# A change to a kernel

A Trainium2 kernel in raw Bass. Each change is traced through the code before it is run; then its result is given, and at the end why.

## The inputs

From the reference program:

~~~python
D_MODEL = 2048
BATCH = 1
SEQ = 256
DEPTH = 2
CHUNK = 64
N_MIXERS = 4
HEAD_DIM = 128
MIX_HEADS = D_MODEL // HEAD_DIM
DIFF_QK_DIM = HEAD_DIM // 2
Q_BLOCK = 128
N_BUCKETS = 32
BUCKET_MAX_DIST = 128
GMLP_WIDTH = D_MODEL
GMLP_BLOCK = 128
GMLP_GROUPS = MIX_HEADS
SWA_WINDOW = 128
SWA_WINDOW_CHUNKS = SWA_WINDOW // CHUNK
SWA_KV_HEADS = MIX_HEADS // 4
SSM_WIDTH = D_MODEL // 2
SSM_GROUP = 16
SSM_GROUPS = SSM_WIDTH // SSM_GROUP
SSM_STATE = 64
MEM_LEN = 256
MEM_HEADS = 4
MEM_WIDTH = MEM_HEADS * HEAD_DIM
FFN_HIDDEN = ((8 * D_MODEL // 3 + 255) // 256) * 256
A_PROJ = 2 * MIX_HEADS * 2 * DIFF_QK_DIM + MIX_HEADS * HEAD_DIM
A_OUT = MIX_HEADS * HEAD_DIM
B_PROJ = 2 * GMLP_WIDTH
B_OUT = GMLP_WIDTH
C_PROJ = (MIX_HEADS + 2 * SWA_KV_HEADS) * HEAD_DIM
C_OUT = MIX_HEADS * HEAD_DIM
D_PROJ = SSM_WIDTH
D_OUT = SSM_WIDTH
EPS = 1e-6
kernel_name = 'hybrid_chunk_causal_trunk'
~~~

The reference program's inputs, by name, type and shape:

~~~text
x: float32 [1, 256, 2048]
mem: float32 [1, 256, 2048]
rel_bias: float32 [32, 16]
norm_mix_g: float32 [2, 2048]
norm_mem_g: float32 [2, 2048]
norm_ffn_g: float32 [2, 2048]
mem_w_kv: float32 [2, 2048, 1024]
mem_q_norm_g: float32 [2, 128]
mem_k_norm_g: float32 [2, 128]
ffn_w_gate: float32 [2, 2048, 5632]
ffn_w_up: float32 [2, 2048, 5632]
ffn_w_down: float32 [2, 5632, 2048]
a_w_in: float32 [1, 2048, 6656]
a_w_out: float32 [1, 2560, 2048]
a_q_norm_g: float32 [1, 64]
a_k_norm_g: float32 [1, 64]
a_lambda_q1: float32 [1, 64]
a_lambda_k1: float32 [1, 64]
a_lambda_q2: float32 [1, 64]
a_lambda_k2: float32 [1, 64]
a_subln_g: float32 [1, 128]
b_w_in: float32 [1, 2048, 4608]
b_w_out: float32 [1, 2560, 2048]
b_ln_g: float32 [1, 2048]
b_ln_b: float32 [1, 2048]
b_w_s: float32 [1, 16, 128, 128]
b_b_s: float32 [1, 16, 128]
c_w_in: float32 [0, 2048, 3584]
c_w_out: float32 [0, 2560, 2048]
c_q_norm_g: float32 [0, 128]
c_k_norm_g: float32 [0, 128]
c_sinks: float32 [0, 16]
d_w_in: float32 [0, 2048, 1536]
d_w_out: float32 [0, 1536, 2048]
d_lambda_re: float32 [0, 64, 64]
d_lambda_im: float32 [0, 64, 64]
d_log_dt: float32 [0, 64]
d_B_re: float32 [0, 64, 64, 16]
d_B_im: float32 [0, 64, 64, 16]
d_C_re: float32 [0, 64, 16, 64]
d_C_im: float32 [0, 64, 16, 64]
d_D: float32 [0, 64, 16]
d_glu_w: float32 [0, 1024, 2048]
d_glu_b: float32 [0, 2048]
~~~

## The kernel

This version passes the check below. Parts that the changes do not touch are left out, as marked.

~~~python
import collections
import math
from contextlib import ExitStack
import numpy as np
import concourse.bass as bass
from concourse import mybir
F32 = mybir.dt.float32
F32R = mybir.dt.float32r
ALU = mybir.AluOpType
ACT = mybir.ActivationFunctionType
AX = mybir.AxisListType
P = 128
D = 2048
SEQ = 256
TOK = SEQ // P
MEM = 256
BLOCK = 512
KT = D // P
HEADS = 16
HD = 128
QK = 64
MEM_HEADS = 4
FFN = 5632
FT = FFN // P
OT = (D + MEM_HEADS * HD) // P
CHUNK_KT = 2
RING = 4
QT = D // BLOCK
HPB = BLOCK // HD
# ... lines 30 to 36 left out
IN_CHUNKS = KT // CHUNK_KT
OUT_CHUNKS = OT // CHUNK_KT
DOWN_CHUNKS = FT // CHUNK_KT
PAIRS = FFN // BLOCK
# ... lines 41 to 62 left out
END_SUM_T = (END_SUM[1] + 1, END_SUM[1] + 3)
AHEAD = 3
HOOK = 4
# ... lines 66 to 94 stand in the diff
    return KEPT_AT[layer].index(at - after) + layer * len(KEPT_AT[0])
MIX_PLACE = {2: 2, 4: 0, 6: 1, 3: 3}
MIX_ORDER = ((2, 4, 3, 6), (2, 4, 6))
MIX_SPLIT = ((4, 3, 6, 2), (4, 6, 2))
# ... lines 99 to 101 left out
PAIR_CHUNKS = 2 * IN_CHUNKS
TAIL_UNITS = 4
DOWN = (Plan(DOWN_CHUNKS, (4, 6, 8, 11, 13, 15, 18, 20)), Plan(DOWN_CHUNKS, (5, 7, 10, 12, 15, 17), TAIL_UNITS))
OUT = (Plan(OUT_CHUNKS, (5, 8)), Plan(OUT_CHUNKS, (5, 8)))
# ... lines 106 to 108 left out
MIX_MAKE, MIX_HIGH, MIX_LOW = 6, 5, 4
GATE_UP_HIGH, GATE_UP_LOW = ((1, 3, 6, 8), (4, 7, 9)), ((2, 4, 7, 9), (5, 8, 10))
# ... lines 111 to 124 left out
def unit_steps(at, count, every, transpose_at, output_at):
    def unit(offset):
# ... lines 127 to 151 left out
class Tally:
    def __init__(self):
        self.n = collections.Counter()
    def add(self, name, by=1):
        self.n[name] += by
    def at(self, name, more=0):
        return self.n[name] + more
def trunk(nc, x, mem, rel_bias, norm_mix_g, norm_mem_g, norm_ffn_g, mem_w_kv, mem_q_norm_g,
# ... lines 160 to 163 left out
    with ctx:
        sem = lambda name: ctx.enter_context(nc.semaphore(name))
        sb = lambda name, shape, dt=F32: ctx.enter_context(nc.sbuf_tensor(name, shape, dt))
# ... lines 167 to 266 left out
        aT_lo = sb("aT_lo", [P, FT, SEQ], F32R)
        aT_hi = sb("aT_hi", [P, FT, SEQ], F32R)
        def four_tiles(tensor, k):
            return tensor[:, k:k + 2 * HPB, :].rearrange("p (s a) q -> p s (a q)", a=2)
        gate_up_sums = [(four_tiles(aT_hi, k), four_tiles(aT_lo, k), sum_raw[i])
                        for i, k in enumerate((FT - 2 * HPB, FT - 4 * HPB))]
        gate_up_sums.append((x_hi[:, :, :], x_lo[:, :, :], x_raw))
# ... lines 274 to 294 stand in the diff
                     for plan, other in zip(DOWN, (in_stream[0], in_hidden))]
        out_sums = [(out_hi[i][:, :, :], out_lo[i][:, :, :], out_raw[i]) for i in range(2)]
        out_sets = [[out_sums[i % 2] for i in range(len(plan.sevens))] for plan in OUT]
        raw_tiles = raw[:, :, :, :].rearrange("p r a n -> p (r a) n")
        oT_lo = aT_lo[:, 0:OT, :]
        oT_hi = aT_hi[:, FT - OT:FT, :]
        xqT = (xq_a, xq_b)
        e_diff = e_buf[:, :, :, :].rearrange("p u c k -> p (u c k)")[:, 0:2 * DIFF_WIDTH].rearrange("p (i k) -> p i k", i=2)
        mem_T = ((aT_hi[:, 0:KT, :], aT_lo[:, OT:OT + KT, :]),
                 (aT_hi[:, FT - OT:FT - OT + KT, :], aT_lo[:, 0:KT, :]))
# ... lines 305 to 340 left out
        step = sem("step")
# ... lines 342 to 359 left out
        sums_used = sem("sums_used")
# ... lines 361 to 368 left out
        x_spilled = sem("x_spilled")
# ... lines 370 to 380 left out
        def wait(engine, sem, value):
            if value > 0:
                engine.wait_ge(sem, value)
# ... lines 384 to 408 left out
        def layer_steps(layer, b, cross_step, diff_step):
            if b in ((2, 3), (3, 4))[layer]:
                return (lambda c: cross_step(IN_CHUNKS * (b - 2 - layer) + c)) if cross_step else None, CROSS_HOOK
            if layer == 0 and b >= 4:
                group, third = divmod(b - 4, 3)
                return (lambda c: diff_step(group, IN_CHUNKS * third + c)), DIFF_HOOKS[third]
# ... lines 415 to 422 left out
        DOWN_LAST = ("stream", 2 * QT - 1)
        kept_uses, uses = [], 0
# ... lines 425 to 433 stand in the diff
        @block.sync
        def _(sp):
            tally = Tally()
            def load(w, k0, first_col):
                ring_turn, slot = ring_place(tally)
                if ring_turn > 0:
                    sp.wait_ge(chunk_split, tally.at("chunk", 1 - RING))
                sp.dma_start(raw[:, slot], w[:, k0:k0 + CHUNK_KT, first_col:first_col + BLOCK]
                             ).then_inc(raw_loaded[slot], 16)
                tally.add("chunk")
            def ktiles(w):
                return w.rearrange("(k p) n -> p k n", p=P)
            def load_block(w, b, chunks, steps=None):
                for c in chunks:
                    load(ktiles(w), c * CHUNK_KT, b * BLOCK)
                    if steps is not None:
                        steps(c)
            x_t = x[0].rearrange("(t p) n -> p t n", p=P)
            def kept_transfers(layer, at):
                for i, (after, w) in enumerate(zip(KEPT_LOADS, (ffn_w_gate, ffn_w_up))):
                    n = kept_step(layer, at, after)
                    if n is not None:
                        if i == 0 and n == 0:
                            sp.wait_ge(pow_asked, GIVEN[N_MIX0])
                        elif i == 0 and n == len(KEPT_AT[0]):
                            sp.wait_ge(x_spilled, 16 * 2 * QT)
# ... lines 460 to 466 stand in the diff
                    stored = (high_stored, low_stored)[half]
                    for i, after in enumerate(places):
                        n = kept_step(layer, at, after)
                        if n is not None:
                            sp.wait_ge(ready, n + 1)
                            part = slice(2 * i, 2 * i + 2)
                            sp.dma_start(kept_dram[n, half, :, part, :], tile[:, part, :].bitcast(F32)).then_inc(stored, 16)
                if 0 <= at - X_AGAIN[layer] < QT:
                    j = at - X_AGAIN[layer]
                    for stored in (high_stored, low_stored):
                        sp.wait_ge(stored, 32 * sum(len(steps) for steps in KEPT_AT[:layer + 1]))
                    if layer == 0:
                        sp.dma_start(x_res[:, :, columns(j)], x_t[:, :, columns(j)]).then_inc(x_loaded[j], 16)
# ... lines 480 to 489 stand in the diff
                    half, tile = divmod(i, 4)
                    sp.dma_start((x_hi, x_lo)[half][:, tile, :].bitcast(F32), kept_dram[n, half, :, tile, :]).then_inc(kept_fetched, 16)
            mem_t = mem[0].rearrange("(t p) n -> p t n", p=P)
            def load_memory(i):
                part = slice(i * CHUNK_KT * P, (i + 1) * CHUNK_KT * P)
                sp.dma_start(side[:, :, part], mem_t[:, :, part]).then_inc(mem_loaded[i], 16)
# ... lines 496 to 505 left out
            for i in range(2):
                part = slice(i * QK, (i + 1) * QK)
                sp.dma_start(table[ROW_AQ:ROW_AQ + 1, part], a_q_norm_g).then_inc(table_loaded, 16)
                sp.dma_start(table[ROW_AK:ROW_AK + 1, part], a_k_norm_g).then_inc(table_loaded, 16)
# ... lines 510 to 538 left out
        def _(pe):
# ... lines 540 to 543 left out
            def product(side_T, outs, c, order, first, last_one, ready=(), token_first=False):
                hi, lo = side_T
                _, slot = ring_place(tally)
                pe.wait_ge(chunk_split, tally.at("chunk", 1))
                if c in ready:
                    pe.wait_ge(T_free, tally.at("t"))
                steps = [(a, t) for a in range(CHUNK_KT) for t in range(TOK)]
# ... lines 551 to 564 left out
            def memory_product(c):
# ... lines 566 to 569 left out
                def high_low(side, weights, i):
                    part = slice(i * width, (i + 1) * width)
# ... lines 572 to 580 left out
                for i in range(parts):
                    if i < parts - 1:
                        pe.wait_ge(first_hi, 1)
                    else:
                        pe.wait_ge(hi_ready, tally.at("chunk", 1))
# ... lines 586 to 589 left out
                pe.wait_ge(chunk_split, tally.at("chunk", 1))
# ... lines 591 to 594 left out
            def transpose4(tile, loaded=None):
# ... lines 596 to 600 left out
                wait(pe, T_free, tally.at("t"))
                wait(pe, s_free, asked["diff_scores"])
                wait(pe, exp_done, asked["cross_scores"])
                wait(pe, at_copied, asked["transposed"])
# ... lines 605 to 613 left out
            def spatial_weights(j):
                pe.wait_ge(ws_loaded, 16)
                wait(pe, T_free, tally.at("t"))
                wait(pe, exp_done, asked["cross_scores"])
                wait(pe, at_copied, asked["transposed"])
# ... lines 619 to 640 left out
            def mix(j):
# ... lines 642 to 645 left out
                wait(pe, T_free, tally.at("t"))
# ... lines 647 to 672 left out
            def seven_first(side_T, unit, adds, sums, first, last_one):
                hi, lo = side_T
                _, slot = ring_place(tally)
                pe.wait_ge(chunk_split, tally.at("chunk", 1))
# ... lines 677 to 681 left out
            def seven_second(side_T, unit, place, weights, adds, sums, first, last_one, kept=False):
                hi, lo = side_T
                _, slot = ring_place(tally)
                pe.wait_ge(chunk_split, tally.at("chunk", 1))
# ... lines 686 to 690 left out
                if kept:
                    tally.add("kept")
                    pe.wait_ge(kept_fetched, 16 * len(KEPT_FETCHES) * tally.at("kept"))
                else:
                    tally.add("made")
                    pe.wait_ge(sums_split, tally.at("made"))
# ... lines 697 to 702 left out
                last.then_inc(sums_used, 1)
            def run_pair(pair, plan, side_T, weights, banks, events, fresh=False, end=False, order=None, split=None, extra_mix=False):
                order = order or range(plan.units)
                adds, sums = pair_banks(pair, *banks)
                wait(pe, y0_copied, tally.at("partial"))
                wait(pe, partial_made, tally.at("partial"))
                t_banks[0] = sums[2]
                for c, (u, g) in enumerate(plan.seq):
                    for event in events.get(c, ()):
                        after(*event)
                    if c in plan.first:
                        i = plan.first.index(c)
                        if split is not None:
                            pe.wait_ge(mixes_split, tally.at("mix", split.index(u) + 1))
                        elif fresh:
                            tally.add("mix", 2 if i == 1 and extra_mix else 1)
                            pe.wait_ge(mixes_split, tally.at("mix"))
                        seven_first(side_T, order[u], adds, sums, i == 0, i == len(plan.sevens) - 1)
# ... lines 721 to 727 stand in the diff
                        if plan is GATE_UP_FIRST and c == len(plan.seq) - 1:
                            tally.add("mix", len(split))
                            pe.wait_ge(mixes_split, tally.at("mix"))
                        product(side_T, (adds[g], adds[2 + g]), u, order, u == 0, u == plan.units - 1,
                                token_first=(end and c == len(plan.seq) - 1))
                t_banks[0] = T_BANKS
            def cross_scores(layer, n):
                h0, t = CROSS_UNITS[n]
                u = FIRST_UNIT[f"cross {layer}"] + n
                wait(pe, T_free, tally.at("t"))
                wait(pe, exp_done, u)
# ... lines 739 to 744 left out
            def cross_transpose(layer, n):
                u = FIRST_UNIT[f"cross {layer}"] + n
                pe.wait_ge(exp_done, u + 1)
                wait(pe, T_free, tally.at("t"))
                wait(pe, at_copied, u)
# ... lines 750 to 775 left out
            def diff_scores(n):
                wait(pe, T_free, tally.at("t"))
                wait(pe, s_free, n)
                pe.wait_ge(at_copied, FIRST_UNIT["diff"] + n)
                group = n // HPB
                for t, first, keys in DIFF_PARTS:
                    for i in range(2):
                        part = slice(i * QK, (i + 1) * QK)
# ... lines 784 to 788 left out
            def diff_transpose(n):
                u = FIRST_UNIT["diff"] + n
                pe.wait_ge(probs, n + 1)
                wait(pe, T_free, tally.at("t"))
                wait(pe, at_copied, u)
# ... lines 794 to 824 left out
            stream_T = (hT_hi, hT_lo)
# ... lines 826 to 830 left out
            def memory_piece(i):
                pe.wait_ge(mem_loaded[i], 16)
                wait(pe, T_free, i - 1)
                wait(pe, memory_kept, i - 1)
# ... lines 835 to 871 left out
            for layer, blocks in enumerate((A_BLOCKS, B_BLOCKS)):
                for b, (kind, j, _) in enumerate(blocks):
                    steps, hook = layer_steps(layer, b, lambda at: cross_step(layer, at), diff_step)
# ... lines 875 to 877 left out
                if layer == 0:
# ... lines 879 to 887 left out
                    wait(pe, s_free, HEADS)
# ... lines 889 to 899 left out
                    banks = (2 * parity[0], 2 * (parity[0] ^ 1))
                    events = {HOOK: [("stream", 3)]}
                else:
                    banks = (2 * parity[0], 2 * (parity[0] ^ 1))
                    run_pair(PAIRS + 1, OUT[0], mixer_T, out_sets[0], banks, {HOOK: [("mix", QT - 1)], HOOK + 2: [("gated", QT - 1)]},
                             fresh=True, order=OUT_ORDER)
# ... lines 906 to 915 stand in the diff
                              DOWN_DONE_T: [("collected", 0), ("stream", 2)]}
                else:
                    events = {DOWN_NEXT: [("final", 1)]}
                run_pair(PAIRS + 1, DOWN[1], hidden_T, down_sums[1], banks, events, fresh=True, end=(layer == 1))
# ... lines 920 to 922 left out
        def _(act):
            tally = Tally()
            def splits(count, tiles=CHUNK_KT):
                for _ in range(count):
                    ring_turn, slot = ring_place(tally)
                    act.wait_ge(raw_loaded[slot], ring_turn * 16 + 16)
                    if ring_turn > 0:
                        act.wait_ge(chunk_used, tally.at("chunk", 1 - RING))
                    nc.scalar.activation(w_hi[:, slot, 0:tiles], raw[:, slot, 0:tiles], ACT.Copy).then_inc(hi_ready, 1)
                    tally.add("chunk")
            def high_sums(weights):
                act.wait_ge(weights_summed, tally.at("made", 1))
                nc.scalar.activation(weights[0], weights[2][:, :, :], ACT.Copy).then_inc(sums_hi, 1)
                tally.add("made")
            def high_mix(place, made=1):
                act.wait_ge(mixes_made, tally.at("mix", made))
# ... lines 939 to 943 left out
            def block_banks():
                base = 2 * parity[0]
                parity[0] ^= 1
                act.wait_ge(chunk_used, tally.at("chunk", -AHEAD - 1))
                return base
            def scrap_free():
                wait(act, transposed, tally.at("t"))
                wait(act, sums, tally.at("sums"))
# ... lines 952 to 986 left out
            def stage1(kind, j, untransposed=0):
# ... lines 988 to 999 left out
                elif kind in ("spatial", "gated"):
                    base = block_banks()
                    if kind == "gated":
                        wait(act, y_ready, tally.at("y"))
# ... lines 1004 to 1075 left out
            def run_pair(pair, plan, weights, banks, events, mixes=None, end=False, early=(), made=None, layer=None):
                split = MIX_SPLIT[layer] if layer is not None else None
                _, sums = pair_banks(pair, *banks)
                t_banks[0] = sums[2]
                for c in range(len(plan.seq)):
                    ahead = c + AHEAD
                    if c in early:
                        for event in events.get(c, ()):
                            event()
                    if ahead in plan.second:
# ... lines 1086 to 1092 stand in the diff
                    if c not in early:
                        for event in events.get(c, ()):
                            event()
                    if mixes is not None and c in mixes:
                        i = mixes.index(c)
                        if pair < PAIRS:
                            high_mix(MIX_PLACE[split[i]], MIX_ORDER[layer].index(split[i]) + 1 - i)
                        else:
                            high_mix(i % 2, made[i] if made else 1)
                    if plan.sevens and c == plan.second[-1]:
                        act.wait_ge(chunk_used, tally.at("chunk", -RING))
                        nc.scalar.activation(partial[:, 0, :], bank[sums[0]][:, :], ACT.Copy).then_inc(y0_copied, 1)
                        tally.add("partial")
                t_banks[0] = T_BANKS
            def copy_T(u, width):
                act.wait_ge(at_done, u + 1)
                wait(act, o_done, u - 1)
                nc.scalar.activation(at_T[:, u % 2, 0:width], bank[AT_BANK][:, 0:width], ACT.Copy).then_inc(at_copied, 1)
            def cross_step(layer, at):
                s, tr, _ = cross_steps(at)
                if s is not None:
# ... lines 1114 to 1116 left out
                    wait(act, at_done, u - 1 if layer == 0 else max(u - 1, FIRST_UNIT["cross 1"]))
# ... lines 1118 to 1218 left out
            def spill(j):
                act.dma_start(x_dram[:, :, columns(j)], x_res[:, :, columns(j)]).then_inc(x_spilled, 16)
# ... lines 1221 to 1234 left out
            for layer, blocks in enumerate((A_BLOCKS, B_BLOCKS)):
                for b, (kind, j, _) in enumerate(blocks):
                    steps, hook = layer_steps(layer, b, lambda at: cross_step(layer, at), diff_step)
                    previous += outputs_due(layer, b)
                    if layer == 0 and b == 0:
                        steps = bias_in_cross
                    run_block(previous, IN_CHUNKS, steps=steps, hook=hook, kept=(layer, b * IN_CHUNKS))
                    previous = [(kind, j)]
                if layer == 0:
                    previous += [("outputs", QT - 2)]
                    run_block(previous, 2 * OUT_EARLY, hook=HOOK + 1,
                              steps=lambda at: diff_step(QT - 1, at, tail_steps), kept=(0, len(blocks) * IN_CHUNKS))
# ... lines 1247 to 1250 left out
                    banks = (2 * (parity[0] ^ 1), 2 * parity[0])
                    events = {0: [lambda: stage1("stream", 3)], HOOK: [lambda: stage2("stream", 3)]}
                else:
                    banks = (2 * (parity[0] ^ 1), 2 * parity[0])
                    mixes = [tuple(c - OUT_HIGH for c in plan.first) for plan in OUT]
                    events = {0: [lambda: stage1("gated", QT - 1)], HOOK + 2: [lambda: stage2("gated", QT - 1)]}
                    run_pair(PAIRS + 1, OUT[0], out_sets[0], banks, events, mixes[0], made=OUT_MADE[0])
# ... lines 1258 to 1261 left out
                    run_pair(PAIRS, OUT[1], out_sets[1], banks, events, mixes[1], made=OUT_MADE[1])
                    events = {1: [lambda: stage1("stream", first + 2)], 2: [lambda: stage1("stream", first + 3, untransposed=1)],
                              OUT_HOOKS[0]: [lambda: stage2("stream", first + 2)], OUT_HOOKS[1]: [lambda: stage2("stream", first + 3)]}
                def fetch(j):
                    if j == 0:
                        act.wait_ge(x_spilled, 16 * QT * (1, 3)[layer])
                        act.wait_ge(sums_used, tally.at("seven"))
# ... lines 1269 to 1280 stand in the diff
                for j, c in enumerate(FETCH):
                    events.setdefault(c, []).append(lambda j=j: fetch(j))
                run_pair(PAIRS, DOWN[0], down_sums[0], banks, events, mixes[0])
# ... lines 1284 to 1289 left out
                run_pair(PAIRS + 1, DOWN[1], down_sums[1], banks, events, mixes[1], end=(layer == 1))
# ... lines 1291 to 1297 left out
        def _(dve):
# ... lines 1299 to 1303 left out
            def splits(count, tiles=CHUNK_KT):
                for _ in range(count):
                    _, slot = ring_place(tally)
                    dve.wait_ge(hi_ready, tally.at("chunk", 1))
                    nc.vector.tensor_tensor(w_lo[:, slot, 0:tiles], raw[:, slot, 0:tiles], w_hi[:, slot, 0:tiles].bitcast(F32),
                                            ALU.subtract).then_inc(chunk_split, 1)
                    tally.add("chunk")
            sets_used = []
# ... lines 1312 to 1316 left out
                return nc.vector.tensor_tensor(total[:, 3, :], tiles[:, b11, :], total[:, 2, :], ALU.subtract)
            def sum_weights(weights):
                ring_turn, slot = ring_place(tally)
                for s in (slot, slot + 1):
                    dve.wait_ge(raw_loaded[s], ring_turn * 16 + 16)
                wait(dve, sums_used, tally.at("seven", -uses_since(weights, sets_used)))
                sets_used.append(weights[2])
                sums_of(weights[2], raw_tiles, CHUNK_KT * slot).then_inc(weights_summed, 1)
            def sum_kept(layer, at):
                n = kept_step(layer, at, KEPT_SUM)
                if n is not None:
                    dve.wait_ge(kept_loaded, 32 * (n + 1))
                    wait(dve, low_stored, 32 * n)
                    sums_of(x_raw, kept_raw, 0).then_inc(kept_summed, 1)
                n = kept_step(layer, at, KEPT_LOW)
# ... lines 1332 to 1335 left out
            def low_sums(weights):
                hi, lo, total = weights
                tally.add("made")
                dve.wait_ge(sums_hi, tally.at("made"))
                nc.vector.tensor_tensor(lo, total[:, :, :], hi.bitcast(F32), ALU.subtract).then_inc(sums_split, 1)
            def mix_hidden(i, unit, before, source):
                wait(dve, sums_used, before + max(i - 1, 0))
                mix_unit(mix_raw[:, i % 2, :, :], unit, source)
            def mix_unit(mixes, unit, source):
                part = slice(unit * CHUNK_KT, (unit + 1) * CHUNK_KT)
# ... lines 1346 to 1360 left out
            def block_banks(ahead=AHEAD + 1, spare=False):
                dve.wait_ge(chunk_used, tally.at("chunk", -ahead))
# ... lines 1363 to 1367 left out
            def ask_pow(source, count, width):
                q = tally.n["pow"]
                assert ROOTS[q][0] == count
                wait(dve, pow_given, q)
# ... lines 1372 to 1374 left out
            def norm_sums(groups):
                tally.add("sq")
                dve.wait_ge(squares, tally.at("sq"))
                wait(dve, pow_given, tally.n["pow"])
# ... lines 1379 to 1389 left out
            def norm_apply(base, groups, norm):
# ... lines 1391 to 1393 left out
                if norm is not None:
                    wait(dve, transposed, tally.at("t"))
                    for t in range(TOK):
                        part = slice(t * groups, (t + 1) * groups)
# ... lines 1398 to 1430 left out
            def norm_of_stream():
                tally.add("sums", QT)
                dve.wait_ge(sums, tally.at("sums"))
                wait(dve, pow_given, tally.n["pow"])
# ... lines 1435 to 1447 left out
            def stage1a(kind, j, ahead=AHEAD + 1):
# ... lines 1449 to 1454 left out
                elif kind == "cross_out":
                    layer = j
                    dve.wait_ge(o_done, FIRST_UNIT[f"cross {layer}"] + len(CROSS_UNITS))
                    wait(dve, transposed, tally.at("t"))
                    link(nc.vector.reciprocal(r2[:, 0:TOK * MEM_HEADS], cross_sum[:, :, :].rearrange("p t h -> p (t h)")))
                    times_heads(O_BANKS, r2, MEM_HEADS)
                elif kind == "stream":
                    if (kind, j) == DOWN_LAST:
                        dve.wait_ge(chunk_used, tally.at("chunk", -AHEAD - 1))
# ... lines 1464 to 1488 left out
            def gated(j):
# ... lines 1490 to 1492 left out
                wait(dve, transposed, tally.at("t"))
                for t in range(TOK):
                    for i in range(HPB):
                        part = slice(i * P, (i + 1) * P)
# ... lines 1497 to 1500 left out
            def stage2(kind, j, hidden=None):
                part = slice((j % QT) * HPB, (j % QT + 1) * HPB)
# ... lines 1503 to 1506 left out
                elif kind == "cross_out":
                    part = slice(HEADS, HEADS + MEM_HEADS)
# ... lines 1509 to 1524 left out
            def normalise_v(j):
                if j == 0:
                    dve.wait_ge(ln_loaded, 32)
                part = columns(j)
# ... lines 1529 to 1543 left out
            def take_pair(adds, layer, reused=False):
                dve.wait_ge(chunk_used, tally.at("chunk", -AHEAD - 1))
# ... lines 1546 to 1553 left out
            def collect(sums, half=None):
                tally.add("partial")
                dve.wait_ge(y0_copied, tally.at("partial"))
                dve.wait_ge(sums_used, tally.at("seven"))
# ... lines 1558 to 1570 left out
            def run_pair(pair, plan, weights, banks, events, mixes=None, half=None, end=False, early=(), make=MIX_MAKE,
                         source=(aT_hi, aT_lo), order=None, layer=None):
                split = MIX_SPLIT[layer] if layer is not None else None
                order = order or range(plan.units)
                sums = pair_banks(pair, *banks)[1]
                t_banks[0] = sums[2]
                before = tally.n["seven"]
                for c in range(len(plan.seq)):
                    ahead = c + AHEAD
# ... lines 1580 to 1600 stand in the diff
                            event()
                    if not end or ahead < len(plan.seq):
                        splits(1, 1 if ahead in plan.second else CHUNK_KT)
# ... lines 1604 to 1606 left out
                    if half is not None and c + make in plan.first:
                        i = plan.first.index(c + make)
                        mix_hidden(i, order[plan.sevens[i]], before, source)
# ... lines 1610 to 1639 left out
            def cross_step(layer, at):
                s, _, _ = cross_steps(at)
                if s is not None:
# ... lines 1643 to 1645 left out
                    wait(dve, exp_done, u - 1)
# ... lines 1647 to 1649 left out
            def diff_step(group, at, steps_of=diff_steps):
                s, _, _ = steps_of(at)
                if s is not None:
# ... lines 1653 to 1656 left out
                    wait(dve, at_done, u)
# ... lines 1658 to 1720 left out
            def first_stream(c):
                if c % 2 == 1:
                    j = c // 2
                    part = slice(j * HPB, (j + 1) * HPB)
# ... lines 1725 to 1752 left out
            for layer, blocks in enumerate((A_BLOCKS, B_BLOCKS)):
                for b, (kind, j, _) in enumerate(blocks):
                    steps, hook = layer_steps(layer, b, lambda at: cross_step(layer, at), diff_step)
# ... lines 1756 to 1765 left out
                if layer == 0:
                    previous += [("outputs", QT - 2)]
                    run_block(previous, 2 * OUT_EARLY, hook=HOOK + 1,
                              steps=lambda at: diff_step(QT - 1, at, tail_steps),
# ... lines 1770 to 1774 left out
                    banks = (2 * (parity[0] ^ 1), 2 * parity[0])
                    events = {0: [lambda: stage1a("stream", 3)], HOOK: [lambda: stage2("stream", 3)]}
                else:
                    banks = (2 * (parity[0] ^ 1), 2 * parity[0])
# ... lines 1779 to 1783 left out
                    run_pair(PAIRS + 1, OUT[0], out_sets[0], banks, events, mixes[0], half=0, **mixer)
                    def take_out(half):
                        dve.wait_ge(chunk_used, tally.at("chunk", -AHEAD - 1))
                        adds = pair_banks(PAIRS + 1 - half, *banks)[0]
# ... lines 1788 to 1793 left out
                    events[OUT_EXTRA[0]] = [lambda: mix_unit(mixes_at[MIX_PLACE[MIX_EXTRA]][2], MIX_EXTRA, (hT_hi, hT_lo))]
                    events[OUT_EXTRA[2]] = [lambda: low_mix(MIX_PLACE[MIX_EXTRA])]
# ... lines 1796 to 1808 stand in the diff
                fetches[0] += 1
                run_pair(PAIRS, DOWN[0], down_sums[0], banks, events, mixes[0], half=0)
                first_adds = pair_banks(PAIRS, *banks)[0]
                down_adds[0] = pair_banks(PAIRS + 1, *banks)[0]
                ready = y_ready if layer == 0 else x_final
                def take_first():
                    dve.wait_ge(chunk_used, tally.at("chunk", -AHEAD - 1))
# ... lines 1816 to 1818 left out
                def take_third():
                    dve.wait_ge(chunk_used, tally.at("chunk", -AHEAD - 1))
# ... lines 1821 to 1828 left out
            for t in range(TOK):
                if t == 0:
                    dve.wait_ge(first_token_done, 1)
                else:
                    dve.wait_ge(chunk_used, tally.at("chunk"))
# ... lines 1834 to 1836 left out
        def _(pool):
# ... lines 1838 to 1842 left out
            def sum_weights(weights, used):
                ring_turn, slot = ring_place(tally)
                b11, b21, b12, b22 = range(CHUNK_KT * slot, CHUNK_KT * slot + 4)
                total = weights[2]
                for s in (slot, slot + 1):
                    pool.wait_ge(raw_loaded[s], ring_turn * 16 + 16)
                wait(pool, sums_used, used)
                link(nc.gpsimd.tensor_tensor(total[:, 0:2, :], raw_tiles[:, b22:b21:-1, :], raw_tiles[:, b21:b22 + 1:2, :],
                                             ALU.subtract))
# ... lines 1852 to 1864 stand in the diff
                                    pattern=[[-1, P]], channel_multiplier=1).then_inc(consts, 1)
            pool.wait_ge(biasT_loaded, 16)
# ... lines 1867 to 1869 left out
            for q, (count, norm) in enumerate(ROOTS):
# ... lines 1871 to 1874 left out
                if norm in (N_FFN0, N_FFN1):
                    layer = (N_FFN0, N_FFN1).index(norm)
# ... lines 1877 to 1892 stand in the diff
        "b_w_in", "b_w_out", "b_ln_g", "b_ln_b", "b_w_s", "b_b_s"]
def kernel(**inputs):
# ... lines 1895 to 1908 left out
~~~

## The check

Each version is built for the chip and then run in the instruction-level simulator with its race detector on. The run must end, and the outputs must be finite and agree with the reference within bounds. A version can fail by a data race, a semaphore race, a deadlock, NaN or inf, wrong values, a read of memory that it has not written, or a refusal by the build. The simulator fills memory that was never written with NaN and refuses most reads of bytes that still belong to an earlier tile. The race detector takes semaphore waits and drains, with what follows from them, as order. Queue order serves between TensorE's matmuls and transposes, except in the row-tile case below; on another engine it does not order a compute instruction's write after an earlier compute instruction's read, whatever the distance. It also counts as data races, when nothing orders them, two engines on one PSUM bank and 32-partition quadrant, reads included; two matmuls from different row tiles of one tiling mode into one bank and quadrant; and two Pool instructions in which different Q7 cores both read or both write the same 16 partitions, the cores being counted from each operand's start partition. A wait on an engine's compute instruction covers its earlier compute instructions. Most reads of SBUF or PSUM bytes last written under another tensor's name are refused, padding included.

## Change 1, to the kernel above

~~~diff
--- before.py
+++ after.py
@@ -66,29 +66,35 @@
 KEYS_HOOK = 5
 CROSS_HOOK = 7
 class Plan:
-    def __init__(self, units, sevens=(), tail=0):
-        self.units, self.sevens = units, sevens
+    def __init__(self, units, sevens=(), tail=0, kept=None):
+        self.units, self.sevens, self.kept = units, sevens, kept
         self.seq = [(u, g) for u in range(units - tail) for g in range(2)]
         self.seq += [(u, g) for g in range(2) for u in range(units - tail, units)]
         self.first = tuple(2 * u for u in sevens)
         self.second = tuple(2 * u + 1 for u in sevens)
         self.after = tuple(2 * u + 2 for u in sevens)
-GATE_UP, GATE_UP_FIRST = Plan(IN_CHUNKS, (2, 3, 4, 6)), Plan(IN_CHUNKS, (4, 6))
-GATE_UP_LAST = Plan(IN_CHUNKS, (2, 4, 6))
+GATE_UP_FIRST, GATE_UP_LAST = Plan(IN_CHUNKS, (4, 6)), Plan(IN_CHUNKS, (2, 4, 6))
+GATE_UP_EARLY, GATE_UP_LATE = Plan(IN_CHUNKS, (2, 3, 4, 6), kept=2), Plan(IN_CHUNKS, (2, 3, 4, 6), kept=3)
 LATE = (FT - 4 * HPB) // HPB + 1
-LATE_SETS = ((2, 0, 2), (0, 2, 0), (2, 2, 2))
+LATE_SETS = {PAIRS - 2: (0, 2, 0), PAIRS - 1: (2, 2, 2)}
 SPILL, FETCH = (1, 3, 5, 7), (1, 3, 5, 7)
 GATE_UP_PARTS = tuple(u // 2 for u in GATE_UP_LAST.sevens)
-KEPT_UNIT = 2
-KEPT_PAIRS = range(1, LATE)
-KEPT = [(layer, pair) for layer in range(2) for pair in KEPT_PAIRS]
-KEPT_AT = ((-1, 12, 23, 35, 47, 59, 71, 83, 95), (21, 33, 45, 57, 68))
-KEPT_SUM, KEPT_HIGH, KEPT_LOW = 0, 2, 3
-KEPT_LOADS, KEPT_STORES_HIGH, KEPT_STORES_LOW = (1, 2), (10, 11), (12, 13)
+KEPT_PAIRS = [range(1, last + 1) for last in (9, 8)]
+KEPT = [(layer, pair) for layer in range(2) for pair in KEPT_PAIRS[layer]]
+KEPT_AT = ((-1, 12, 21, 30, 39, 49, 58, 67, 76, 85, 97), (18, 27, 37, 47, 57, 66))
+assert len(KEPT) == sum(len(steps) for steps in KEPT_AT)
+KEPT_SUM, KEPT_HIGH, KEPT_LOW = 0, 1, 2
+KEPT_LOADS, KEPT_STORES_HIGH, KEPT_STORES_LOW = (2, 3), (8, 9), (10, 11)
 KEPT_FETCHES = (-2, -1, 1, 2, 4, 5, 7, 8)
 MIXER_LOADS = (12, 25, 33)
 SPILL_AGAIN = (5, 6, 7, 8)
 X_AGAIN = (KEPT_AT[0][-1] + 12 + 3, KEPT_AT[1][-1] + 12 + 3)
+def plan_of(layer, pair):
+    if pair == 0:
+        return GATE_UP_FIRST
+    if pair in KEPT_PAIRS[layer]:
+        return GATE_UP_EARLY if pair < LATE else GATE_UP_LATE
+    return GATE_UP_LAST
 def kept_step(layer, at, after):
     if at - after not in KEPT_AT[layer]:
         return None
@@ -274,21 +280,18 @@
         mixes_at = [(mix_hi[:, i], mix_lo[:, i], mix_raw[:, i]) for i in range(2)]
         mixes_at.append((mix_hi2[:, :, :], mix_lo2[:, :, :], mix_raw2[:, :, :]))
         mixes_at.append((mix_hi3[:, :, :], mix_lo3[:, :, :], mix_raw3[:, :, :]))
-        def buffers(pair):
-            if pair >= LATE:
-                return [gate_up_sums[i] for i in LATE_SETS[pair - LATE]]
+        def buffers(layer, pair):
             if pair == 0:
                 return [gate_up_sums[1], gate_up_sums[0]]
-            made = iter([gate_up_sums[(pair + i) % 2] for i in range(len(GATE_UP.sevens) - 1)])
-            return [gate_up_sums[2] if u == KEPT_UNIT else next(made) for u in GATE_UP.sevens]
-        def is_kept(pair, u):
-            return pair in KEPT_PAIRS and u == KEPT_UNIT
+            plan = plan_of(layer, pair)
+            if plan.kept is None:
+                return [gate_up_sums[i] for i in LATE_SETS[pair]]
+            made = iter([gate_up_sums[(pair + i) % 2 if pair < LATE else 0] for i in range(len(plan.sevens) - 1)])
+            return [gate_up_sums[2] if u == plan.kept else next(made) for u in plan.sevens]
         def uses_since(weights, history):
             if weights[2] in history:
                 return history[::-1].index(weights[2])
             return len(history)
-        def plan_of(pair):
-            return GATE_UP_FIRST if pair == 0 else GATE_UP if pair < LATE else GATE_UP_LAST
         in_stream = [(four_tiles(hT_hi, k), four_tiles(hT_lo, k), down_raw[i]) for i, k in enumerate((0, KT // 2))]
         in_hidden = (four_tiles(aT_hi, 0), four_tiles(aT_lo, 0), used_raw)
         down_sums = [[(in_stream[1], other)[i % 2] for i in range(len(plan.sevens))]
@@ -425,9 +428,9 @@
         for layer in range(2):
             uses += sum(len(plan.sevens) for plan in OUT) * layer
             for pair in range(PAIRS):
-                for u in plan_of(pair).sevens:
+                for u in plan_of(layer, pair).sevens:
                     uses += 1
-                    if is_kept(pair, u):
+                    if u == plan_of(layer, pair).kept:
                         kept_uses.append(uses)
             uses += sum(len(plan.sevens) for plan in DOWN)
         block = ctx.enter_context(nc.Block())
@@ -460,7 +463,8 @@
                         if n > 0:
                             sp.wait_ge(high_stored, 32 * n)
                         at_layer, pair = KEPT[n]
-                        part = slice(KEPT_UNIT * CHUNK_KT, (KEPT_UNIT + 1) * CHUNK_KT)
+                        unit = plan_of(at_layer, pair).kept
+                        part = slice(unit * CHUNK_KT, (unit + 1) * CHUNK_KT)
                         sp.dma_start(kept_raw[:, CHUNK_KT * i:CHUNK_KT * (i + 1), :], ktiles(w[at_layer])[:, part, columns(pair)]
                                      ).then_inc(kept_loaded, 16)
                 for half, (places, ready, tile) in enumerate(((KEPT_STORES_HIGH, kept_high, x_hi), (KEPT_STORES_LOW, kept_low, x_lo))):
@@ -480,10 +484,10 @@
                     else:
                         sp.dma_start(x_res[:, :, columns(j)], x_dram[:, :, columns(j)]).then_inc(x_fetched, 16)
             def kept_fetch(layer, pair, at):
-                if pair in KEPT_PAIRS and at in KEPT_FETCHES:
+                if pair in KEPT_PAIRS[layer] and at in KEPT_FETCHES:
                     i = KEPT_FETCHES.index(at)
                     n = KEPT.index((layer, pair))
-                    if i == 0 and pair == KEPT_PAIRS[0]:
+                    if i == 0 and pair == 1:
                         sp.wait_ge(x_spilled, 16 * QT * (1, 3)[layer])
                     elif i == 0:
                         sp.wait_ge(sums_used, kept_uses[n - 1])
@@ -721,7 +725,7 @@
                     elif c in plan.second:
                         i = plan.second.index(c)
                         seven_second(side_T, order[u], i % 2 if pair >= PAIRS else MIX_PLACE[u], weights[i], adds, sums, i == 0, i == len(plan.sevens) - 1,
-                                     is_kept(pair, u))
+                                     u == plan.kept)
                         if i == len(plan.sevens) - 1:
                             tally.add("partial")
                     else:
@@ -906,10 +910,10 @@
                     run_pair(PAIRS, OUT[1], mixer_T, out_sets[1], banks, {OUT_HOOKS[0]: [("stream", 0)], OUT_HOOKS[1]: [("stream", 1)]},
                              fresh=True, order=OUT_ORDER, extra_mix=True)
                     events = {OUT_HOOKS[0]: [("stream", 2)], OUT_HOOKS[1]: [("stream", 3)]}
-                run_pair(0, plan_of(0), stream_T, buffers(0), banks, events, split=MIX_SPLIT[layer])
+                run_pair(0, plan_of(layer, 0), stream_T, buffers(layer, 0), banks, events, split=MIX_SPLIT[layer])
                 hidden = {GATE_HOOK: [("hidden", 0)]}
                 for pair in range(1, PAIRS):
-                    run_pair(pair, plan_of(pair), stream_T, buffers(pair), banks, hidden)
+                    run_pair(pair, plan_of(layer, pair), stream_T, buffers(layer, pair), banks, hidden)
                 run_pair(PAIRS, DOWN[0], hidden_T, down_sums[0], banks, hidden, fresh=True)
                 if layer == 0:
                     events = {HOOK: [("stream", 0)], DOWN_NEXT: [("stream", 1)],
@@ -1086,7 +1090,7 @@
                         splits(1, 1)
                         i = plan.second.index(ahead)
                         tally.add("seven")
-                        if not is_kept(pair, plan.sevens[i]):
+                        if plan.sevens[i] != plan.kept:
                             high_sums(weights[i])
                     elif not end or ahead < len(plan.seq):
                         splits(1)
@@ -1269,12 +1273,12 @@
                     act.dma_start(x_res[:, :, columns(j)], x_dram[:, :, columns(j)]).then_inc(x_fetched, 16)
                 for j, c in enumerate(SPILL):
                     events.setdefault(c, []).append(lambda j=j: spill(j))
-                run_pair(0, plan_of(0), buffers(0), banks, events, GATE_UP_HIGH[layer], layer=layer)
+                run_pair(0, plan_of(layer, 0), buffers(layer, 0), banks, events, GATE_UP_HIGH[layer], layer=layer)
                 def hidden_events(hidden):
                     return {0: [lambda: take_pair(layer)],
                             GATE_HOOK: [lambda: stage2("hidden", layer, hidden)]}
                 for pair in range(1, PAIRS):
-                    run_pair(pair, plan_of(pair), buffers(pair), banks, hidden_events(aT_hi[:, (pair - 1) * HPB:pair * HPB, :]),
+                    run_pair(pair, plan_of(layer, pair), buffers(layer, pair), banks, hidden_events(aT_hi[:, (pair - 1) * HPB:pair * HPB, :]),
                              early=(GATE_HOOK,))
                 mixes = [tuple(c - MIX_HIGH for c in plan.first) for plan in DOWN]
                 events = hidden_events(aT_hi[:, FT - HPB:FT, :])
@@ -1580,21 +1584,21 @@
                     def next_sums():
                         if ahead in plan.first:
                             i = plan.first.index(ahead)
-                            if is_kept(pair, plan.sevens[i]):
+                            if plan.sevens[i] == plan.kept:
                                 sets_used.append(weights[i][2])
-                            elif i == 0 and LATE <= pair < PAIRS:
+                            elif i == 0 and LATE <= pair < PAIRS and plan.kept is None:
                                 dve.wait_ge(weights_summed, tally.at("made", 1))
                                 sets_used.append(weights[i][2])
                             else:
                                 sum_weights(weights[i])
-                    if pair != KEPT_PAIRS[0]:
+                    if pair != 1:
                         next_sums()
                     if ahead in plan.after:
                         i = plan.after.index(ahead)
-                        if not is_kept(pair, plan.sevens[i]):
+                        if plan.sevens[i] != plan.kept:
                             low_sums(weights[i])
                         tally.add("seven")
-                    if pair == KEPT_PAIRS[0]:
+                    if pair == 1:
                         next_sums()
                     if c in early:
                         for event in events.get(c, ()):
@@ -1796,13 +1800,13 @@
                     run_pair(PAIRS, OUT[1], out_sets[1], banks, events, mixes[1], half=1, **mixer)
                     events = {0: [lambda: take_out(1)], OUT_HOOKS[0]: [lambda: stage2("stream", first + 2)],
                               OUT_HOOKS[1]: [lambda: stage2("stream", first + 3)]}
-                run_pair(0, plan_of(0), buffers(0), banks, events, GATE_UP_LOW[layer], layer=layer)
+                run_pair(0, plan_of(layer, 0), buffers(layer, 0), banks, events, GATE_UP_LOW[layer], layer=layer)
                 def hidden_events(pair, part):
                     hidden = (aT_lo[:, part, :], aT_hi[:, part, :])
                     return {0: [lambda: take_pair(pair_banks(pair - 1, *banks)[0], layer, pair == PAIRS)],
                             GATE_HOOK: [lambda: stage2("hidden", layer, hidden)]}
                 for pair in range(1, PAIRS):
-                    run_pair(pair, plan_of(pair), buffers(pair), banks, hidden_events(pair, slice((pair - 1) * HPB, pair * HPB)),
+                    run_pair(pair, plan_of(layer, pair), buffers(layer, pair), banks, hidden_events(pair, slice((pair - 1) * HPB, pair * HPB)),
                              early=(GATE_HOOK,))
                 mixes = [tuple(c - MIX_LOW for c in plan.first) for plan in DOWN]
                 events = hidden_events(PAIRS, slice(FT - HPB, FT))
@@ -1852,13 +1856,13 @@
                 link(nc.gpsimd.tensor_tensor(total[:, 2, :], raw_tiles[:, b12, :], total[:, 0, :], ALU.subtract))
                 nc.gpsimd.tensor_tensor(total[:, 3, :], raw_tiles[:, b11, :], total[:, 2, :], ALU.subtract
                                         ).then_inc(weights_summed, 1)
-            def sum_pair(pair):
+            def sum_pair(layer, pair):
                 start = tally.n["chunk"]
-                tally.n["chunk"] = start + plan_of(pair).first[0]
-                before = [weights[2] for weights in buffers(pair - 1)]
-                sum_weights(buffers(pair)[0], tally.at("seven", -uses_since(buffers(pair)[0], before)))
+                tally.n["chunk"] = start + plan_of(layer, pair).first[0]
+                before = [weights[2] for weights in buffers(layer, pair - 1)]
+                sum_weights(buffers(layer, pair)[0], tally.at("seven", -uses_since(buffers(layer, pair)[0], before)))
                 tally.n["chunk"] = start + PAIR_CHUNKS
-                tally.add("seven", len(plan_of(pair).sevens))
+                tally.add("seven", len(plan_of(layer, pair).sevens))
             nc.gpsimd.memset(halves[:, :], -0.5)
             link(nc.gpsimd.memset(ident[:, :], 0.0))
             nc.gpsimd.affine_select(out=ident[:, :], in_=ident[:, :], compare_op=ALU.not_equal, fill=1.0, base=0,
@@ -1877,16 +1881,14 @@
                     blocks = 4 + sum(len(b) for b in (A_BLOCKS, B_BLOCKS)[:layer + 1])
                     tally.n["chunk"] = (IN_CHUNKS * blocks + QT * OUT_CHUNKS * (layer + 1) + PAIR_CHUNKS
                                         + layer * (PAIRS * PAIR_CHUNKS + QT * DOWN_CHUNKS))
-                    per_layer = sum(len(plan_of(p).sevens) for p in range(PAIRS)) + sum(len(p.sevens) for p in DOWN)
-                    tally.n["seven"] = (layer * (per_layer + sum(len(p.sevens) for p in OUT)) + len(GATE_UP_FIRST.sevens))
+                    layer_0 = sum(len(plan_of(0, p).sevens) for p in range(PAIRS)) + sum(len(p.sevens) for p in DOWN)
+                    tally.n["seven"] = (layer * (layer_0 + sum(len(p.sevens) for p in OUT)) + len(GATE_UP_FIRST.sevens))
                     for pair in range(1, PAIRS):
-                        if is_kept(pair, plan_of(pair).sevens[0]):
+                        if pair in KEPT_PAIRS[layer]:
                             tally.add("chunk", PAIR_CHUNKS)
-                            tally.add("seven", len(plan_of(pair).sevens))
+                            tally.add("seven", len(plan_of(layer, pair).sevens))
                             continue
-                        if pair == LATE:
-                            pool.wait_ge(x_spilled, 16 * QT * (1, 3)[layer])
-                        sum_pair(pair)
+                        sum_pair(layer, pair)
 _INS = ["x", "mem", "rel_bias", "norm_mix_g", "norm_mem_g", "norm_ffn_g", "mem_w_kv", "mem_q_norm_g",
         "mem_k_norm_g", "ffn_w_gate", "ffn_w_up", "ffn_w_down", "a_w_in", "a_w_out", "a_q_norm_g",
         "a_k_norm_g", "a_lambda_q1", "a_lambda_k1", "a_lambda_q2", "a_lambda_k2", "a_subln_g",
~~~

### Trace

1. Hunks in order.
 - Constants: `Plan` gains `kept`; `GATE_UP` becomes `GATE_UP_EARLY` (kept 2) and `GATE_UP_LATE` (kept 3). `KEPT_PAIRS` is now per layer. `KEPT_AT`, the kept hooks and `LATE_SETS` change. `plan_of` takes a layer.
 - `buffers(layer, pair)`: late kept pairs draw every made set from `gate_up_sums[0]` and the kept one from set 2 (`x_hi`, `x_lo`, `x_raw`).
 - `kept_uses`, `kept_transfers` and `kept_fetch` follow the layer and the unit.
 - PE, ACT and DVE `run_pair` test `plan.kept`. DVE uses Pool's sum only when `plan.kept is None`.
 - Pool: `sum_pair(layer, pair)`, all kept pairs skipped, and the `x_spilled` wait removed.

2. Counts. FT = 44 and HPB = 4, so LATE = 28/4 + 1 = 8, and PAIRS = 11. Kept pairs are 1..9 in layer 0 and 1..8 in layer 1, 17 in all. `KEPT_AT` has 11 + 6 = 17 steps, so the assert holds. `LATE_SETS` is indexed only for pair 10 in layer 0 and pairs 9 and 10 in layer 1; both keys exist.

3. Does set 0 collide with the hidden tiles? Set 0 is aT tiles 36..43 and set 1 is 28..35. Pair 8 writes the hidden of pair 7 (tiles 28..31), and pair 9 writes 32..35. Pair 10 writes 36..39 and uses only set 2. Set 1 is last used in pair 7. No collision.

4. Kept production. Steps are at least 9 apart. For a step k, SP stores high at k+8 and k+9 and low at k+10 and k+11. The next load is at k+11 and waits `high_stored` 32*n, which is already issued. The next DVE sum at k+9 waits `low_stored` 32*n. The DVE splits run three chunks ahead of its step, so SP's ring condition `1 - RING` still lets it reach k+11. `X_AGAIN[0]` is 112, after the last store at 97+11 = 108; layer 1 has 81 after 77. No cycle shows on the printed lines.

5. Pool without `x_spilled`. In layer 0, pair 10's first set is 2. `buffers(0, 9)` is [0, 2, 0, 0], so `uses_since` is 2, and the wait covers the kept unit of pair 9. That PE use waited `kept_fetched`, and SP's first fetch came after `x_spilled`. In layer 1, pair 9 begins with set 0, last used at the end of pair 8 (uses_since 0). DVE's set 2 sum at unit 4 waits before+1-3 = before-2, which is pair 8's kept use. The removed wait is implied transitively.

6. Kept fetches. The fetch for pair 9 in layer 0 waits `kept_uses[n-1]`, the second use of pair 8 (chunk 7), and starts near the end of that pair. PE waits 16 * 8 per kept unit. This matches the eight entries of `KEPT_FETCHES`.

7. Made sums in pair 8. Units are 2, 3, 4, 6; first = (4, 6, 8, 12), second = (5, 7, 9, 13), after = (6, 8, 10, 14). Let before be `seven` on entry.
 - c = 1: unit 2, set 0. History from pair 7 is kept, 1, 0, 1, so uses_since is 1 and the wait is before-1, exact.
 - c = 3: unit 3 appends set 2 to `sets_used`. Then `low_sums` of unit 2 reads `sum_raw[0]`, and `seven` becomes before+1.
 - c = 5: `next_sums` runs first, for unit 4 and set 0 again. History ends 0, 2, so uses_since is 1. `seven` is still before+1, since unit 3's `after` (8) is counted later in this trip. The wait is `sums_used >= before`.
 - Unit 2's use is number before+1, so this wait is one too low.
 - c = 9: unit 6. `seven` is before+3, uses_since is 0, and the wait is before+3, exact.

8. Was the same lag harmless in the old plan? There unit 4's set was last used in the preceding pair at chunk 13, with many `chunk_used` and `hi_ready` waits between. Old late pairs had no kept append between, and gave before+1 for unit 4, exact. Now the previous use is four chunks earlier in the same pair.

9. Does another wait cover the DVE write of `sum_raw[0]` at c = 5 after the DVE read in `low_sums` at c = 3?
 - `raw_loaded` for chunks 8 and 9: SP's load of chunk 9 waited `chunk_split >= start+6`, the split of chunk 5, issued at c = 2. The read at c = 3 comes after it; only the split of chunk 6 (start+7) would cover it.
 - `hi_ready` at c = 4 is start+8. ACT's split of chunk 7 waited `chunk_used >= start+4`, chunks 0..3 only. PE chunk 5, which waits `sums_split`, is not included.
 - Queue order on VectorE does not put a write after an earlier read in this check. The Trainium skill's VectorE page also says its DRAIN is no data-visibility fence between consecutive operations.
 - Events at `GATE_HOOK` could bring a self wait between; that constant and the hidden branch of `stage2` are left out.

10. The high part: ACT writes set 0's hi for unit 4 at c = 6 after `chunk_used >= start+6`, which includes chunk 5. Whether that increment stands on the last of the sum matmuls or earlier is in left-out lines. The separate `last.then_inc(sums_used, 1)` was the intended guard, and it is now reached only at before. The low part follows through `sums_hi`, with the same dependence.

11. Pair 9 in layer 0 has the same pattern at unit 4. Its unit 2 waits on before with uses_since 0, exact. Pair 8 in layer 1 repeats the pattern. Pair 10, with (2, 2, 2), stays exact.

12. Weighing. Counts, Pool and kept storage close. The reuse of set 0 between units 2 and 4 of a `GATE_UP_LATE` pair has a `sums_used` wait one too low, and no printed line orders the DVE overwrite of `sum_raw[0]` after its earlier read. Real timing would probably keep the values right, so a data race report is the likely failure, unless a hidden self wait covers it.

Verdict before the run: it fails with a data race (chance of passing: 36 in 100).

### Result

The version failed with a data race.

~~~text
RaceCondition: Single-core race (core 0)
WRITE(sum_raw0) without proper synchronization with prior op READ(aT_lo) which is PE instruction #4129, but this WRITE is only synchronized with PE instructions through #4118.
Prior Instruction I-6913 :  PE Matmult out=[dt.float32@bank3_set:[[512, 128], [1, 512]]] in=[dt.float32r@aT_lo_set+9216:[[11264, 128], [1, 512]], dt.float32r@mix_hi2_set:[[512, 128], [1, 128]]] start_tensor_calc=False stop_tensor_calc=False tile_size=(128, 128) tile_position=(0, 0) 
Current Instruction I-19619 : DVE TensorTensor wait:S[sums_used]>=30 out=[dt.float32@sum_raw0_set:[[2048, 128], [1, 1024]]] in=[dt.float32@raw_set+1536:[[4096, 128], [-512, 2], [1, 512]], dt.float32@raw_set+512:[[4096, 128], [1024, 2], [1, 512]]] op=AluOpType.subtract  update:S[step]++1
~~~

## Trying a fix

Step 7 found it: layer 0 enters pair 8 with 2 + 7 * 4 = 30 uses, so unit 4's DVE write of `sum_raw0` waits `sums_used` >= 30. PE #4129 reads tile 36 of `aT_lo` with `mix_hi2`: unit 2, use 31. Coverage ends at #4118; the names likely share bytes.

~~~diff
--- before.py
+++ after.py
@@ -1324,5 +1324,5 @@
                 for s in (slot, slot + 1):
                     dve.wait_ge(raw_loaded[s], ring_turn * 16 + 16)
-                wait(dve, sums_used, tally.at("seven", -uses_since(weights, sets_used)))
+                wait(dve, sums_used, len(sets_used) - uses_since(weights, sets_used))
                 sets_used.append(weights[2])
                 sums_of(weights[2], raw_tiles, CHUNK_KT * slot).then_inc(weights_summed, 1)
~~~

The history counts every use already begun, so unit 4 in each `GATE_UP_LATE` pair waits for before + 2 - 1 = before + 1. Lagging waits in early pairs also become exact. A longer wait could deadlock against a hidden event, but pair 10 already waits for unit 2's use at the same trip. The remaining risks are a left-out use of `sets_used`, which would break its equality with `seven`, and a second fault in later kept pairs. Chance of passing: 76 in 100.

The patched version passed the check.

The run confirms that making the `sums_used` wait exact removes the race, and that the longer waits cause no deadlock in the check; the patched version was not run on a chip. The patch cures the fault and gives up no part of the change. It also makes the lagging waits of the early pairs exact, which no run tested alone. That `sum_raw0` and `aT_lo` share bytes was a guess at left-out lines.

## Why change 1 failed

The deciding rule is in the check: a write needs a wait that covers the earlier read on another engine. Before the change, no pair used set 0 or set 1 twice with a kept unit between. The early plan's unit 4 took a set last used in the preceding pair, and the late plan counted each use before the next wait. The Trainium skill's architecture page says that engines run in parallel and synchronise only through semaphores, so a lagging PE on a chip could read overwritten sums. That harm is not run.

The trace in hindsight. Step 7 decided it.

Step 9 followed a different victim, DVE's own read in `low_sums`; the message names PE's read of `aT_lo`.

Step 8 is false where it says "Old late pairs had no kept append between, and gave before+1 for unit 4". The old values were before-1, before and before+1 for pairs 8, 9 and 10, all exact.

Step 10's "The low part follows through `sums_hi`" speaks only of the write in `low_sums`, with the same dependence, and it misses a hazard if the names share bytes, as the message indicates: the write of the total, with its wait one too low, can already overwrite the low part.

Steps 9 and 10 left doubts on unprinted lines (`GATE_HOOK`, the hidden branch, where PE increments). The failing run settles that nothing covered PE's read; it does not settle DVE's own read, nor where PE increments `chunk_used`. The patched version's pass shows that waiting for unit 2's use at c = 5 closes no cycle in the check.

To carry over. When a plan changes the order or the reuse of its buffers, recompute each wait formed from a use counter minus a history distance. Check that both have counted the same entries at that trip or, where the wait comes out too low, that another wait covers the earlier use.
